# A change to a kernel

A Trainium2 kernel in Tile. Each change is traced through the code before it is run; then its result is given, and at the end why.

## The inputs

From the reference program:

~~~python
D_MODEL = 1024
BATCH = 1
SEQ = 1024
DEPTH = 1
N_META = 16
CHUNK = 64
META_PAD = (-N_META) % CHUNK
DN_HEADS = 8
DN_DK = 128
DN_DV = 128
DN_QK = DN_HEADS * DN_DK
DN_VW = DN_HEADS * DN_DV
DN_CONV = 5
SC_WIDTH = 1024
SC_CONV = 3
D_FF = -(-8 * D_MODEL // (3 * 256)) * 256
RMS_EPS = 1e-6
L2_EPS = 1e-6
SPLIT_SIZES = [DN_QK, DN_QK, DN_VW, DN_VW, 2 * DN_HEADS, 2 * DN_HEADS,
               SC_WIDTH, SC_WIDTH, SC_WIDTH, D_MODEL, D_MODEL]
W_IN_COLS = sum(SPLIT_SIZES)
SPLIT_POINTS = list(np.cumsum(SPLIT_SIZES)[:-1].tolist())
kernel_name = "hybrid_deltanet_shortconv_encoder"
_drawn_inputs = setup_inputs
def setup_inputs(seed: int = 0) -> dict:
    key = jax.random.key(seed)
    ks = jax.random.split(key, 20)
    f32 = jnp.float32
    def nrm(k, shape, scale):
        return jax.random.normal(k, shape, f32) * scale
    x = jax.random.normal(ks[0], (BATCH, SEQ, D_MODEL), f32)
    meta_tokens = nrm(ks[1], (N_META, D_MODEL), 1.0)
    norm1_w = 1.0 + nrm(ks[2], (DEPTH, D_MODEL), 0.02)
    w_in = nrm(ks[3], (DEPTH, D_MODEL, W_IN_COLS), D_MODEL ** -0.5)
    dn_conv_w = nrm(ks[4], (DEPTH, DN_CONV, DN_QK * 2 + DN_VW), DN_CONV ** -0.5)
    A_log = jnp.log(jax.random.uniform(ks[5], (DEPTH, 2, DN_HEADS), f32, 1.0, 16.0))
    dt = jnp.exp(jax.random.uniform(ks[6], (DEPTH, 2, DN_HEADS), f32, np.log(1e-3), np.log(1e-1)))
    dt_bias = dt + jnp.log(-jnp.expm1(-dt))
    dn_norm_w = 1.0 + nrm(ks[7], (DEPTH, DN_DV), 0.02)
    sc_conv_w = nrm(ks[8], (DEPTH, SC_CONV, SC_WIDTH), SC_CONV ** -0.5)
    w_branch_dn = nrm(ks[9], (DEPTH, DN_VW, D_MODEL), DN_VW ** -0.5)
    w_branch_sc = nrm(ks[10], (DEPTH, SC_WIDTH, D_MODEL), SC_WIDTH ** -0.5)
    w_out = nrm(ks[11], (DEPTH, D_MODEL, D_MODEL), D_MODEL ** -0.5)
    norm2_w = 1.0 + nrm(ks[12], (DEPTH, D_MODEL), 0.02)
    w_gate_up = nrm(ks[13], (DEPTH, D_MODEL, 2 * D_FF), D_MODEL ** -0.5)
    w_down = nrm(ks[14], (DEPTH, D_FF, D_MODEL), D_FF ** -0.5)
    final_norm_w = 1.0 + nrm(ks[15], (D_MODEL,), 0.02)
    return {"x": x, "meta_tokens": meta_tokens, "norm1_w": norm1_w, "w_in": w_in,
            "dn_conv_w": dn_conv_w, "A_log": A_log, "dt_bias": dt_bias, "dn_norm_w": dn_norm_w,
            "sc_conv_w": sc_conv_w, "w_branch_dn": w_branch_dn, "w_branch_sc": w_branch_sc,
            "w_out": w_out, "norm2_w": norm2_w, "w_gate_up": w_gate_up, "w_down": w_down,
            "final_norm_w": final_norm_w}
def setup_inputs(seed=0):
    import zlib
    import numpy as np
    out = dict(_drawn_inputs(seed))
    spreads = {}
    factors = {'meta_tokens': 3.73,
     'norm1_w': 2.724,
     'dn_norm_w': 29.639,
     'norm2_w': 13.373,
     'final_norm_w': 8.189}
    for name, (base, spread) in spreads.items():
        noise = np.random.default_rng([zlib.crc32(name.encode()), seed]).standard_normal(out[name].shape)
        drawn = base * np.exp(spread * noise) if base else spread * noise
        out[name] = __import__('jax').numpy.asarray(drawn.astype(out[name].dtype))
    for name, factor in factors.items():
        out[name] = (out[name] * factor).astype(out[name].dtype)
    return out
~~~

## The kernel

This version passes the check below. Parts that the changes do not touch are left out, as marked.

~~~python
from contextlib import ExitStack
import concourse.bass as bass
import concourse.tile as tile
from concourse import mybir
from concourse.masks import make_identity
from concourse._compat import with_exitstack
F32 = mybir.dt.float32
F32R = mybir.dt.float32r
I32 = mybir.dt.int32
AF = mybir.ActivationFunctionType
ALU = mybir.AluOpType
PSUM = bass.MemoryType.PSUM
DRAM = bass.MemoryType.DRAM
P = 128
D = 1024
KT = 8
SEQ = 1024
META = 16
L = SEQ + META
C0 = 48
LP = C0 + L
H = 8
NC = 8
# ... lines 24 to 30 left out
def encoder_layer(ctx: ExitStack, tc: tile.TileContext, x, meta, norm1_w, w_in,
# ... lines 32 to 37 left out
    keep = ctx.enter_context(tc.tile_pool(name="keep", bufs=1))
    keep.tile([P, 24], F32, name="pad")
    wp = ctx.enter_context(tc.tile_pool(name="wp", bufs=2))
    ap_ = ctx.enter_context(tc.tile_pool(name="ap", bufs=1))
    ps = ctx.enter_context(tc.tile_pool(name="ps", bufs=3, space=PSUM))
    dr = ctx.enter_context(tc.tile_pool(name="dr", bufs=1, space=DRAM))
    cnt = {"n": 0}
    def uid(s):
        cnt["n"] += 1
        return f"{s}_{cnt['n']}"
    def s4(n=1024):
        return tp.tile([P, 1024], F32, tag="s4", name=uid("s4"), bufs=4)[:, :n]
    def psm():
        return ps.tile([P, 512], F32, tag="m", name=uid("pm"), bufs=3)
# ... lines 52 to 62 stand in the diff
    def transpose(dst, src, n=P):
        nc.tensor.transpose(dst, src, ident[:n, :n])
# ... lines 65 to 68 left out
    def rawtile(shape):
        raw_slots.append(raw_slots.pop(0))
        pool, tag = raw_slots[-1]
        return pool.tile(shape, F32, tag=tag, name=uid("raw"), bufs=1)
    def wtiles(shape):
        return [wp.tile(shape, F32R, tag=g, name=uid(g), bufs=2) for g in ("wh", "wl")]
# ... lines 75 to 109 left out
    def norm_T(t, rs, hn):
# ... lines 111 to 115 left out
        for g in range(2):
            pt = psany().rearrange("p (k t) -> p k t", k=4)
# ... lines 118 to 129 left out
        b22, t1, t2, t3 = (m[:, :, c] for m in m32)
# ... lines 131 to 135 left out
    def turn_T2(c):
        b21h, b21l = (m[:, :, c].bitcast(F32) for m in mov["B21"])
        t2 = m32[2][:, :, c]
# ... lines 139 to 144 left out
    z_d = [dr.tile([P, SEQ], F32, name=f"z_d{i}") for i in range(H)]
    o_d = [dr.tile([P, SEQ], F32, name=f"o_d{i}") for i in range(KT)]
    xn_d = [dr.tile([P, D], F32, name=f"xn_d{i}") for i in range(KT)]
    cols = keep.tile([P, 25], F32, name="cols")
# ... lines 149 to 157 left out
    d1 = ph1.enter_context(tc.tile_pool(name="d1", bufs=1))
# ... lines 159 to 161 left out
    HOP, TOPE, DEP = 200, 370, 127
# ... lines 163 to 165 left out
    T = {"pe": 0.0, "dve": 0.0, "act": 0.0, "pool": 0.0}
    def on(e, ns, ready=0.0):
        T[e] = max(T[e], ready, T["pe"]) + ns
# ... lines 169 to 172 left out
    def V(n, kind=0):
        return on("dve", (68 + 1.042 * n, 130 + 1.042 * n, 130 + 0.52 * n)[kind])
    def A(n):
        return on("act", 144 + 0.834 * n)
    class Job:
        def __init__(self, gen):
            self.gen, self.ready, self.done, self.spent = gen, T["pe"], False, 0.0
        def step(self):
            t0 = T["dve"]
            r = next(self.gen, "end")
            if r == "end":
                self.done = True
# ... lines 185 to 187 left out
    lanes = {"conv": [], "short": [], "fs": [], "norm": []}
    spent = {"conv": 0.0, "short": 0.0, "fs": 0.0, "norm": 0.0}
    def enqueue(lane, gen):
# ... lines 191 to 193 left out
        lanes[lane].append(j)
        return j
    def force(job):
        for q in lanes.values():
            if job in q:
                while not job.done:
# ... lines 200 to 206 stand in the diff
        a, b = (d1.tile([P, 2, L], F32, tag="kq", name=uid("tt"), bufs=3).rearrange("p a t -> p (a t)")[:, :2048]
                .rearrange("p (k t) -> p k t", k=4) for _ in range(2))
# ... lines 209 to 215 left out
        for name, t, terms in (
# ... lines 217 to 220 left out
            for k in (slice(0, 2), slice(2, 4)):
                x0 = terms[0]
                x0 = x0[0](x0[1], k, x0[2]) if isinstance(x0, tuple) else x0[:, k]
                for op, *y in terms[1:]:
                    y = y[0](y[1], k, y[2]) if len(y) == 3 else y[0][:, k]
                    nc.vector.tensor_tensor(out=t[:, k], in0=x0, in1=y, op=op)
                    V(1024)
# ... lines 228 to 230 left out
    def pump():
        while T["dve"] <= T["pe"] + 700:
# ... lines 233 to 245 left out
            if len(cand) > 1 and "short" in cand:
                cand.remove("short")
            k = min(cand, key=lambda q: spent[q])
            T["dve"] = max(now, lanes[k][0].ready)
            spent[k] += lanes[k][0].step() * WEIGHT[k]
            if lanes[k][0].done:
# ... lines 252 to 266 left out
    def row_buffer():
        if len(raws) >= 3:
# ... lines 269 to 275 stand in the diff
            while st_["rows"] < h0 + hn + 4:
                yield max(T["pe"], T["dve"]) + 300
            for t in (0, 1, 3, 4):
                nc.vector.scalar_tensor_tensor(out=acc, in0=raw[:, h0 + t:h0 + t + hn], scalar=wc[:, t, col:col + 1],
                                               in1=acc, op0=ALU.mult, op1=ALU.add)
                V(hn, 1)
                yield T["dve"] + DEP
            nc.scalar.activation(acc, acc, AF.Silu)
            on("act", 0, T["dve"] + HOP)
            t = A(hn)
        yield t
    def u_qkv(h, i, w):
        st_ = heads[h]
# ... lines 289 to 291 left out
        for ci, (t0, n) in enumerate(QUERY if i == 1 else QCH):
            po = psm()
            yield from dense_steps(po, w, hx, t0, n, sweep=(h == i == ci == 0))
            if raw is None:
                if i == 0:
                    while freed < h - 2:
                        T["pe"] += 100
                        yield
                    st_["kq"] = d1.tile([P, 2, L], F32, tag="kq", name=uid("kq"), bufs=3)
                    st_["vT"] = d1.tile([P, L], F32, tag="vT", name=uid("vT"), bufs=2)
                dst = (st_["kq"][:, 0], st_["kq"][:, 1], st_["vT"])[i]
# ... lines 303 to 307 left out
            nc.scalar.activation(dst[:, t0:t0 + n], po[:, :n], AF.Copy, scale=wc[:, 2, col:col + 1])
# ... lines 309 to 311 left out
            if ci == 1:
                job = enqueue("conv", conv_job(raw, dst, col, sub, META if i == 1 else 0))
                raws.append(job)
        key = ("tk", "tq", "tv")[i]
        def watch():
            return job.done
# ... lines 318 to 324 stand in the diff
            for t in range(1, 3):
                nc.vector.scalar_tensor_tensor(out=yc[:, :512], in0=cx[:, 1 + t + 512 * i:1 + t + 512 * i + 512],
                                               scalar=cols[:, 8 * t + j:8 * t + j + 1], in1=yc[:, :512],
                                               op0=ALU.mult, op1=ALU.add)
                V(512, 1)
                yield T["dve"] + DEP
            nc.sync.dma_start(yc_d[j][:, 512 * i:512 * i + 512], yc[:, :512])
    def u_short(j, i, w):
        st_ = shorts[j]
        if i < 2:
            for t0, n in ((14, 322), (336, 320), (656, 384)):
                po = psm()
                yield from dense_steps(po, w, hx, t0, n)
                if "cx" not in st_:
                    st_["cx"] = row_buffer()
                    nc.gpsimd.memset(st_["cx"][:, 1026:1028], 0.0)
                    raws.append(Job(iter(())))
# ... lines 342 to 345 left out
                else:
                    nc.vector.tensor_tensor(out=sl, in0=po[:, :n], in1=sl, op=ALU.mult)
                    V(n)
            if i == 1:
                st_["yc"] = []
                st_["job"] = enqueue("short", short_job(st_["cx"], j, st_["yc"]))
                raws[st_["ri"]] = st_["job"]
# ... lines 353 to 360 stand in the diff
                po = psm()
                yield from dense_steps(po, w, hx, META + 512 * i2, 512)
                yc = ycs[i2]
                nc.vector.tensor_tensor(out=yc, in0=po, in1=yc, op=ALU.mult)
                V(512)
                nc.sync.dma_start(p_d[j][:, 512 * i2:512 * i2 + 512], yc)
    def u_z(h, w):
        for i in range(2):
            po = psm()
            yield from dense_steps(po, w, hx, META + 512 * i, 512)
            th = half_buffer()[:, :512]
            nc.scalar.activation(th, po, AF.Silu)
            A(512)
            nc.sync.dma_start(z_d[h][:, 512 * i:512 * i + 512], th)
# ... lines 375 to 377 left out
    def fs_job(h, fN, fP):
        for j in range(31):
            n = 31 - j
            r = j // 2 + 1
            tm = dn.tile([P, 136], F32, tag="tm", name=uid("tm"), bufs=1)
            tv = tm[:, :r * n].rearrange("p (r i) -> p r i", r=r)
# ... lines 384 to 397 left out
    lock = {"scan": None}
    def take(who):
        while lock["scan"] is not None:
            yield T["pe"] + 100
        lock["scan"] = who
    def g_decay(h, st_):
        st_["exp"] = {}
        PQ = st_["PQ"] = PQs[h % 2]
# ... lines 406 to 409 left out
        def masked(i):
            nc.vector.tensor_tensor(out=PQ[:, i], in0=PQ[:, i], in1=mask2, op=ALU.add)
            V(256)
        arrived = []
        for i0, i1 in ((0, 6), (6, 8)) if h > 1 else ((0, 8),):
            for i in range(i0, i1):
                while h > 1 and heads[h - 2]["steps"] <= i:
                    yield T["pe"] + 100
                arrived.append(fetch(i))
# ... lines 419 to 423 left out
            yield T["dve"] + HOP
            on("act", LOAD)
            for i in range(i0, i1):
                for d, c in enumerate((i, NC - 1 - i)):
                    hd = d * 8 + h
                    nc.scalar.activation(PQ[:, i, d], PQ[:, i, d], AF.Exp, bias=negG2[:, c, hd:hd + 1])
                    st_["exp"][c, d] = on("act", 295)
            on("act", LOAD)
            yield T["act"]
# ... lines 433 to 442 stand in the diff
        def square(src, dst, p=P):
            jk = dn.tile([P, P], F32, tag="jk", name=uid("jk"))
            nc.scalar.activation(jk[:p], src, AF.Square, accum_out=dst)
            return on("act", 400)
        def tok(c2):
            pt = psd().rearrange("p (c a d) -> p c a d", c=2, a=2)
            for c in range(2):
                for a, s in ((0, kT), (1, qT)):
                    transpose(pt[:, c, a], s[:, cs(2 * c2 + c)])
            return pt, pe(4 * 107)
        pt = psd()
        transpose(pt[:, :P], kT[:, 0:P])
        mm(pt[:, P:P + META], kT[:, 0:P], kT[:, 0:META], start=True, stop=True)
# ... lines 456 to 458 left out
        nc.scalar.copy(kn[:, 8], pt[:, :P])
        A(P)
        square(pt[:META, :P], ssk[:META, 8:9], META)
        Nm = dn.tile([META, META], F32, tag="Nm", name=uid("Nm"), bufs=2)
        st_["Nm"] = Nm
        nc.vector.tensor_tensor(out=Nm, in0=pt[:META, P:P + META], in1=Dm[:, h], op=ALU.mult)
        V(META, 1)
        yield max(T["act"], T["dve"])
        for c2 in range(4):
            pt, t = nxt
# ... lines 469 to 494 left out
        NP = st_["NP"] = NPs[h % 2]
        PQ = st_["PQ"]
# ... lines 497 to 501 left out
        for n, c in enumerate(order):
# ... lines 503 to 515 left out
            both = PQf[:, a:b + 1:b - a]
# ... lines 517 to 536 left out
    def g_inv(h, st_):
        NP = st_["NP"]
# ... lines 539 to 554 left out
        yield V(256) - TOPE + DEP
        nc.vector.transpose(fN.rearrange("p i (s x) -> p i s x", s=2),
                            E.rearrange("p d c i -> p i (d c)").unsqueeze(2).broadcast_to([P, 32, 2, 2 * NC]))
        yield V(1024) - TOPE + DEP
        job = enqueue("fs", fs_job(h, fN, fP))
        while not job.done:
            yield T["pe"] + 100
        XT = dn.tile([P, 2, 512], F32, tag="fN", name=uid("XT"))
        Z = XT[:, 0].rearrange("p (d c i) -> p d c i", d=2, c=NC)
        X64 = XT[:, 1].rearrange("p (c i) -> p c i", c=NC)
# ... lines 565 to 567 left out
        yield V(512) - TOPE + DEP
        W = dn.tile([P, 16, 32], F32, tag="fP", name=uid("W")).rearrange("p (d c) i -> p d c i", d=2)
        nc.vector.transpose(W, Z)
        yield V(512) + HOP - TOPE
        yield from take("inv")
        pairs = ((0, 0, 1), (0, 2, 3), (1, 1, 0), (1, 3, 2))
        T2 = dn.tile([P, NC, 32], F32, tag="T2", name=uid("T2"))
        rows_, turned_ = (W, Z), (Z, W)
# ... lines 576 to 582 stand in the diff
        t = pe(1150)
        for d, b in ((0, 2), (0, 3), (1, 0), (1, 1)):
            diag(d, b)
# ... lines 586 to 593 stand in the diff
                if a in (0, 3):
                    mm(px[B(b), c], rows_[d][B(b), d, c], T2[B(b), c], start=True, stop=True)
# ... lines 596 to 600 left out
        nc.vector.tensor_copy(X64[B(1), :, 0:32], px[B(1)])
        nc.vector.tensor_copy(X64[B(2), :, 32:64], px[B(2)])
        t = on("dve", 920)
# ... lines 604 to 615 stand in the diff
        yield pe(1000)
        nc.scalar.mul(T3, pt, -1.0)
        t = A(512)
# ... lines 619 to 625 stand in the diff
        yield pe(1000)
        nc.scalar.copy(NP[lo, :, 0, hi], pp[lo])
        A(512)
# ... lines 629 to 660 stand in the diff
        yield pe(215)
        w = dn.tile([P, P], F32, tag="w0", name=uid("w"))
        nc.vector.tensor_scalar(out=w, in0=bank[:, 0], scalar1=ce[:, 8, 0:1], scalar2=None, op0=ALU.mult)
        yield V(P, 1)
        mm(bank[:, 1], kn[:, 8], w, start=True, stop=True)
        yield pe(215)
        S0 = dn.tile([P, P], F32, tag="S0", name=uid("S"), bufs=2)
        nc.vector.tensor_copy(S0, bank[:, 1])
        yield V(P, 1)
        S = [S0, None]
        seen = set()
        for i in range(NC):
            cd = (i, NC - 1 - i)
            hd = (h, 8 + h)
            act_ = [d for d in range(2) if S[d] is not None]
            near += i == NEAR
            b1, b2 = newbank(), newbank()
            for d in act_:
                mm(b1[:, d], kT[:, cs(cd[d])], S[d], start=True, stop=True)
            t = pe(215 * len(act_))
            for d in act_:
                mm(b2[:, d], qT[:, cs(cd[d])], S[d], start=True, stop=True)
            pe(215 * len(act_))
            yield t
            r0 = [vS[:, cd[0]], vS[:, cd[1]]]
            for d in act_:
                c = cd[d]
                r0[d] = dn.tile([P, P], F32, tag=f"r{d}", name=uid("r0"))
                nc.vector.scalar_tensor_tensor(out=r0[d], in0=b1[:, d], scalar=negEG[:, c, hd[d]:hd[d] + 1], in1=vS[:, c],
# ... lines 690 to 698 stand in the diff
            w = [None, None]
            v2 = [None, None]
            for d in range(2):
                c = cd[d]
                w[d] = dn.tile([P, P], F32, tag=f"w{d}", name=uid("w"))
                nc.scalar.activation(w[d], b1[:, 2 + d], AF.Copy, scale=ce[:, c, d:d + 1])
                t = A(P)
            for d in range(2):
                c = cd[d]
                v2[d] = dn.tile([P, P], F32, tag=f"v2{d}", name=uid("v2"))
                nc.scalar.activation(v2[d], b1[:, 2 + d], AF.Copy, scale=cc[:, c, d:d + 1])
                A(P)
            yield t
            if i < NC - 1:
                for d in range(2):
                    mm(b1[:, d], kn[:, cd[d]], w[d], start=True, stop=True)
                t = pe(430)
            for d in range(2):
                mm(b2[:, 2 + d], PQ[:, i, d], v2[d], start=True, stop=True)
            t2 = pe(430)
            st_["steps"] = i + 1
            if i < NC - 1:
# ... lines 721 to 730 left out
            else:
                freed += 1
                yield t2
            for d in range(2):
# ... lines 735 to 738 left out
                if d not in act_:
                    nc.scalar.copy(oacc[c], b2[:, 2 + d])
                    A(P)
                    continue
                if first:
                    nc.scalar.activation(oacc[c], b2[:, d], AF.Copy, scale=eg)
                    A(P)
                else:
                    nc.vector.scalar_tensor_tensor(out=oacc[c], in0=b2[:, d], scalar=eg, in1=oacc[c],
                                                   op0=ALU.mult, op1=ALU.add)
                    V(P, 1)
                nc.vector.tensor_tensor(out=oacc[c], in0=b2[:, 2 + d], in1=oacc[c], op=ALU.add)
                V(P)
                if not first:
                    jk = dn.tile([P, P], F32, tag="jk", name=uid("jk"))
# ... lines 754 to 759 stand in the diff
            V(9)
# ... lines 761 to 767 stand in the diff
            yield T["pe"] + 300
# ... lines 769 to 787 stand in the diff
                 for h in range(H) for i, off in enumerate((OK, OQ, OV))]
    fill_units = [(OZ + h * P, lambda w, h=h: u_z(h, w), None, None) for h in range(H)]
    fill_units += [(off + j * P, lambda w, j=j, i=i: u_short(j, i, w), None, i)
                   for j in range(8) for i, off in enumerate((OSC, OSX))]
# ... lines 792 to 798 stand in the diff
    def pick():
        mid = fill_units and fill_units[0][3] == 1
        if qkv_units and qkv_ok() and not (mid and qkv_units[0][3] == 2):
            u = qkv_units.pop(0)
        elif fill_units:
# ... lines 804 to 809 left out
    def split_part(u, i):
        u[3][0] = i + 1
        k = slice(4 * (i // 2), 4 * (i // 2) + 4)
        if i % 2:
            nc.vector.tensor_tensor(out=u[1][1][:, k], in0=u[2][:, k], in1=u[1][0][:, k].bitcast(F32), op=ALU.subtract)
            V(512)
        else:
# ... lines 817 to 823 stand in the diff
            ndec += 1
        h = nnorm
        if h < H and ndec and h < scaled_heads + 3 and not norms and all(k in heads[h] and heads[h][k]() for k in ("tk", "tq")):
            norms.append([g_norm(h, heads[h]), T["dve"] + HOP, h])
            nnorm += 1
        h = nmeta
        if h < H and not metas and heads[h].get("Nm_done"):
            metas.append([g_meta(h, heads[h]), T["dve"] + HOP, h])
            nmeta += 1
        h = ninv
# ... lines 834 to 864 stand in the diff
        warm = st.tile([P, 1], F32, name="warm")
        nc.gpsimd.memset(warm, 0.0)
        nc.scalar.activation(warm, warm, AF.Square)
        baT = d1.tile([P, L], F32, tag="vT", name="baT", bufs=2)[:64]
        wba = st.tile([P, KT, 64], F32R, name="wba")
        raw_ba = st.tile([P, KT, 32], F32, name="wba_raw")
        rows = st.tile([P, 2, P], F32, name="rows")
        wc = c1.tile([P, 5, 24], F32, name="wc")
# ... lines 873 to 879 stand in the diff
            if t == 0:
                nc.sync.dma_start(xs[0][:META], meta)
# ... lines 882 to 884 left out
        def root(t):
            p = size(t)
            nc.scalar.activation(jk[:p], xs[t][:p], AF.Square, scale=RD, accum_out=rss[t][:p, 0:1])
# ... lines 888 to 891 left out
                nc.vector.scalar_tensor_tensor(out=xs[t][:p, c], in0=xs[t][:p, c], scalar=rss[t][:p, 1:2], in1=w1row[:p, c],
                                               op0=ALU.mult, op1=ALU.mult)
# ... lines 894 to 900 stand in the diff
        def part(t, g):
            p = size(t)
            cols_ = slice(C0 + P * t, C0 + P * t + p)
            return banks[t, g], high_tiles[g][:, :, cols_], cols_, p
        def highs(t):
            for g in range(2):
                bank, h_, _, p = part(t, g)
                nc.scalar.copy(h_, bank[:, :, :p])
        def lows(t, g):
            bank, h_, cols_, p = part(t, g)
            for i2, l_ in enumerate(low_tiles[g:1 + 2 * g]):
                k2 = slice(2 * i2, 2 * i2 + l_.shape[1])
                nc.vector.tensor_tensor(out=l_[:, :, cols_], in0=bank[:, k2, :p], in1=h_[:, k2].bitcast(F32), op=ALU.subtract)
        def small_gates(ci):
            t0, n = QCH[ci]
            po = psd()
# ... lines 917 to 922 left out
        def steps(g, n=KT):
# ... lines 924 to 969 left out
        pt = psd()
# ... lines 971 to 1021 left out
        steps(gen0)
        for _ in gen0:
# ... lines 1024 to 1028 left out
        steps(gen1)
        for _ in gen1:
            pass
        small_gates(2)
    beta, negG2, negEG, ed, eGl, eG = (c1.tile([P, 9, 16], F32, name=n) for n in ("beta", "negG2", "negEG", "ed", "eGl", "eG"))
    Dm = c1.tile([META, 8, META], F32, name="Dm")
# ... lines 1035 to 1041 stand in the diff
        nc.sync.dma_start(dtb, dt_bias.rearrange("a b c -> a (b c)").broadcast_to([P, 16]))
        nc.sync.dma_start(alg, A_log.rearrange("a b c -> a (b c)").broadcast_to([P, 16]))
        nc.gpsimd.memset(BA, 0.0)
        gcs = [scratch[:, 1008 + 72 * d:1080 + 72 * d].rearrange("p (h c) -> p h c", h=8) for d in range(2)]
        for gc in gcs:
            nc.gpsimd.memset(gc, 0.0)
        pba = psd()
        pbm = psd()
# ... lines 1050 to 1054 left out
        pv = pba.rearrange("p (c a n) -> p c a n", c=8, a=2)
        nc.scalar.copy(BA[:, 0:8], pv[:, :, 0])
        nc.scalar.copy(BA[:META, 8], pbm[:META, 0:32])
        A(512)
        yield T["act"] + HOP
        nc.vector.tensor_tensor(out=BA[:, 0:8], in0=pv[:, :, 1], in1=BA[:, 0:8], op=ALU.add)
# ... lines 1061 to 1095 left out
        for d in range(2):
            pt = psd().rearrange("p (a n) -> p a n", a=4)
# ... lines 1098 to 1109 left out
            pr = psd()
# ... lines 1111 to 1116 left out
        yield T["act"] + HOP
# ... lines 1118 to 1123 left out
        for h in range(H):
            nc.scalar.activation(Dm[:, h], Dm[:, h], AF.Exp, bias=negG2[:META, 8, h:h + 1])
            A(16)
# ... lines 1127 to 1132 stand in the diff
    def tri(m, diag, up):
        nc.gpsimd.memset(m, 1.0)
# ... lines 1135 to 1148 left out
    meta_inv = [dn.tile([P, P], F32, name=f"meta_inv{i}") for i in range(2)]
# ... lines 1150 to 1152 left out
    decs.append([g_gates(), T["pe"], None])
# ... lines 1154 to 1166 left out
        for n_, _ in enumerate(u[0][1](u[1])):
# ... lines 1168 to 1172 left out
        for _ in g:
            pass
    ph1.close()
    tp = ctx.enter_context(tc.tile_pool(name="tp", bufs=1))
    def big(tag, shape, dtype=F32R):
        return tp.tile(shape, dtype, tag=tag, name=uid(tag))
    mg = [None, None]
    lo, hi = slice(0, 512), slice(512, 1024)
    halves = (lo, hi)
# ... lines 1182 to 1192 left out
    def halved(pr, k, n):
# ... lines 1194 to 1196 left out
        h_, l_ = (pool.tile([P, D], F32R, tag=g, name=uid(g), bufs=2 if g[0] == "w" else 1) for g in tags)
# ... lines 1198 to 1202 left out
    def seven(pairs, X, Y, tok, evict, between, moving={}, snap=snap, last_first=False):
        p1s = u2s = p5s = None
        ready = []
        for n, (key, bank, first) in enumerate((("A", X, True), ("B", Y, True), ("C", X, False), ("D", Y, True),
# ... lines 1207 to 1209 left out
            for k in range(4):
                h_, l_ = ready.pop(0) if ready else halved(pairs[key], k, 512 if key in moving else D)
# ... lines 1212 to 1247 left out
    def g_block(d, key, r, c):
        block(L_(d, key), w_gate["b" if d is gb else "a"], r, c)
# ... lines 1250 to 1258 left out
    yc = s4(SEQ)
    nc.sync.dma_start(yc, yc_d[7])
    for i in range(2):
        po = psany()
        dense(po, w, hx, C0 + META + 512 * i, 512)
        nc.vector.tensor_tensor(out=yc[:, halves[i]], in0=po, in1=yc[:, halves[i]], op=ALU.mult)
        front.pop(0)()
    nc.sync.dma_start(p_d[7], yc)
    for f in front:
# ... lines 1268 to 1274 stand in the diff
    def pieces(n=4):
        return [t[:, halves[i]] for t in (s4() for _ in range(n // 2)) for i in range(2)]
    def evict_gate(dst):
        def evict(r, half, bank, plus):
            for t in range(4):
                if plus is None:
# ... lines 1281 to 1283 left out
                    nc.scalar.activation(x_, bank[t], AF.Tanh, scale=0.5)
                else:
                    x_ = plus[t]
                    add(x_, bank[t], x_)
# ... lines 1288 to 1293 stand in the diff
        [[], [lambda: by_two(sub, L_(gb, "F"), L_(gb, "B"), L_(gb, "C"))], [], [], []],
        [[lambda: (new(ga, "E", "b2"), g_block(ga, "E", 1, 0), t_block(ga, "E", "T3"))], [], [], [], []],
# ... lines 1296 to 1301 left out
    during_ga = [
# ... lines 1303 to 1309 left out
         [lambda: by_two(sub, R_(sc, "E"), R_(sc, "C"), R_(sc, "E"))],
         [lambda: by_two(sub, L_(sc, "C"), L_(sc, "C"), L_(sc, "E"))], []],
# ... lines 1312 to 1317 stand in the diff
    def sc_late():
        PF, PG = sc["F"], sc["G"] = pair("ah0"), pair("ah1")
        p_block(PF[:, :, hi], 1, 1)
        block(PG[:, :, lo], w_bsc, 1, 1)
    def gate_half(src, j, half, ths):
        if j % 2 == 0:
            ths.append(s4())
        th = ths[-1][:, halves[j % 2]]
        nc.sync.dma_start(th, src[j][:, halves[half]])
        return th
    def evict_sc(r, half, bank, plus):
        ths = []
        for t in range(4):
            th = gate_half(tb_d, 4 * r + t, half, ths)
            if mg[r] is None:
                mg[r] = big(("mA", "mB")[r], [P, 4, SEQ], F32)
            x_ = bank[t]
            if plus is not None:
                x_ = plus[t]
                add(x_, bank[t], x_)
            nc.vector.scalar_tensor_tensor(out=mg[r][:, t, halves[half]], in0=th, scalar=1.0, in1=x_,
# ... lines 1339 to 1393 left out
    seven(dn_, bank_d, bank_m, (1, 0), evict_dn, during_dn, last_first=True)
# ... lines 1395 to 1483 left out
        for o_, a, b in ((b11, b12, b11), (b12, b22, b12), (b22, b22, b11), (b21, b21, b22)):
# ... lines 1485 to 1500 left out
    def operands(a, b, k):
        nonlocal step, rings, early
        if step < 2:
            h_, l_ = wtiles([P, D])
        elif step < 4:
            if early is None:
                early = big("mB", [P, 4, D])
            h_, l_ = (early[:, 2 * (step - 2) + i] for i in range(2))
        else:
            if rings is None:
                rings = eighths([ap_.tile([P, 4, D], F32R, tag=f"ah{i}", name=f"ring_h{i}") for i in range(2)]), eighths(low([D]))
            h_, l_ = (r[step % 8] for r in rings)
# ... lines 1513 to 1532 left out
    third = stationary1(2)
# ... lines 1534 to 1537 left out
    p1_2 = [tp.tile([P, 512], F32, tag="t2", name=uid("t2"), bufs=2) for _ in range(2)]
# ... lines 1539 to 1562 left out
            a11, a21 = (tp.tile([P, 512], F32, tag="t2", name=uid("t2"), bufs=2) for _ in range(2))
# ... lines 1564 to 1592 left out
    wfr = big("w2", [P, D], F32)
    nc.sync.dma_start(wfr, final_w.unsqueeze(0).broadcast_to([P, D]))
    rows2 = big("mA", [P, 4, D], F32)
    rows = [s4(D) for _ in range(4)] + [rows2[:, t] for t in range(4)]
    for t in range(KT):
# ... lines 1598 to 1604 stand in the diff
        mm(bank[t], h_[:, c], h_[:, hi], start=first, stop=False)
        mm(bank[t], h_[:, c], l_[:, hi], start=False, stop=False)
        mm(bank[t], l_[:, c], h_[:, hi], start=False, stop=last)
    def accumulate(t, part, po):
        add(rows[t][:, part], po, rows[t][:, part])
    def finish(t, put_off=False):
        ss = keep.tile([P, 4], F32, tag="ss3", name=uid("ss3"), bufs=2)
        r = rows[t]
        o_ = out[t * P:t * P + P]
        if t < 4:
            nc.scalar.activation(junk[:, 0:D], r, AF.Square, scale=RD, accum_out=ss[:, 0:1])
            rsqrt(ss[:, 2:3], ss[:, 0:1], EPS)
            nc.vector.scalar_tensor_tensor(out=r, in0=r, scalar=ss[:, 2:3], in1=wfr, op0=ALU.mult, op1=ALU.mult)
            nc.sync.dma_start(o_, r)
            return
        nc.scalar.activation(junk[:, D:D + 512], r[:, lo], AF.Square, scale=RD, accum_out=ss[:, 1:2])
        rsqrt(ss[:, 2:3], ss[:, 1:2], half_ss[t])
        w_ = hiw[:, (t - 4) * 512:(t - 3) * 512]
        def rest():
            nc.scalar.activation(w_, w_, AF.Copy, scale=ss[:, 2:3])
            nc.sync.dma_start(o_[:, hi], w_)
# ... lines 1626 to 1631 left out
    def half_step(hl, i, first, last):
        h_, l_ = hl
# ... lines 1634 to 1638 left out
    def finish_last(kept, put_off):
        r, o_ = rows[7], out[7 * P:8 * P]
# ... lines 1641 to 1654 left out
    for n, (a, b, bank) in enumerate((("A11", "B11", bank_x), ("A12", "B21", bank_y), ("S2", "T2", bank_x), ("S1", "T1", bank_y),
                                      ("S3", "T3", bank_x), ("S4", "B22", bank_y), ("A22", "T4", bank_x))):
# ... lines 1657 to 1693 left out
def kernel(**inputs):
# ... lines 1695 to 1700 left out
    for name in _INS:
        a = _np.ascontiguousarray(inputs[name])
        arrays[f"in_{name}_dram"] = a
        args.append(nc.dram_tensor(f"in_{name}_dram", a.shape, mybir.dt.from_np(a.dtype), kind="ExternalInput").ap())
    args.append(nc.dram_tensor("out_0_dram", (1, SEQ, D), F32, kind="ExternalOutput").ap())
# ... lines 1706 to 1709 left out
~~~

## The check

Each version is built for the chip and then run in the instruction-level simulator with its race detector on. The run must end, and the outputs must be finite and agree with the reference within bounds. A version can fail by a data race, a semaphore race, a deadlock, NaN or inf, wrong values, a read of memory that it has not written, or a refusal by the build. The simulator fills memory that was never written with NaN and refuses most reads of bytes that still belong to an earlier tile. Tile gives a tile its slot at its first write; tiles of one tag take their slots in the order in which the code first writes them, while other ready work may be reordered; a deadlock over slots is found when the kernel is built.

## Change 1, to the kernel above

~~~diff
--- before.py
+++ after.py
@@ -52,11 +52,13 @@
     def psd():
         return ps.tile([P, 512], F32, tag="e", name=uid("pe"), bufs=2)
     def pss():
-        return ps.tile([P, 512], F32, tag="d", name=uid("pd"), bufs=3)
+        return ps.tile([P, 512], F32, tag="d", name=uid("pd"), bufs=2)
+    def psv():
+        return ps.tile([P, 512], F32, tag="v", name=uid("pv"), bufs=1)
     rot = {"i": 0}
     def psany():
         rot["i"] += 1
-        return (psm, psm, psm, psd, psd, pss, pss, pss)[rot["i"] % 8]()
+        return (psm, psm, psm, psd, psd, pss, pss, psv)[rot["i"] % 8]()
     ident = keep.tile([P, P], F32, name="ident")
     make_identity(nc, ident)
     mm = nc.tensor.matmul
@@ -200,7 +202,7 @@
                     while not q[0].done:
                         q[0].step()
                     q.pop(0)
-    WEIGHT = {"conv": 1.0, "short": 1.0, "fs": 0.33, "norm": 0.1}
+    WEIGHT = {"conv": 1.0, "short": 1.0, "fs": 4.0, "norm": 0.1}
     rest = []
     t_h = {n: dr.tile([P, 4, 512], F32, name=f"sum_{n}") for n in ("T1", "T2", "T3", "T4")}
     def block_sums():
@@ -269,7 +271,9 @@
             force(raws[-3])
         return d1.tile([P, 1044], F32, tag="ra", name=uid("ra"), bufs=3)
     def half_buffer():
-        return d1.tile([P, 520], F32, tag="rb", name=uid("rb"), bufs=3)
+        return d1.tile([P, 512], F32, tag="rb", name=uid("rb"), bufs=1)
+    def conv_buffer():
+        return d1.tile([P, 512], F32, tag="yb", name=uid("yb"), bufs=1)
     def conv_job(raw, dst, col, st_, first):
         for h0, hn in ((first, 520 - first), HALF[1]):
             acc = dst[:, h0:h0 + hn]
@@ -318,7 +322,7 @@
         st_[key] = watch
     def short_job(cx, j, ycs):
         for i in range(2):
-            yc = half_buffer()
+            yc = conv_buffer()
             ycs.append(yc)
             nc.scalar.activation(yc[:, :512], cx[:, 1 + 512 * i:513 + 512 * i], AF.Copy, scale=cols[:, j:j + 1])
             yield A(512)
@@ -353,8 +357,8 @@
             else:
                 st_["ri"] = len(raws) - 1
         else:
-            force(st_["job"])
-            ycs = [half_buffer()[:, :512] for _ in range(2)]
+            force(shorts[-1]["job"])
+            ycs = [half_buffer(), conv_buffer()]
             for i2 in range(2):
                 nc.sync.dma_start(ycs[i2], yc_d[j][:, 512 * i2:512 * i2 + 512])
             for i2 in range(2):
@@ -433,10 +437,10 @@
     def g_norm(h, st_):
         kq = st_["kq"]
         kT, qT = kq[:, 0], kq[:, 1]
-        small = dn.tile([P, 9, 12], F32, tag="small", name=uid("small"), bufs=3)
+        small = dn.tile([P, 9, 11], F32, tag="small", name=uid("small"), bufs=3)
         st_["small"] = small
-        ssk, ssq, rk2, ssk1, y, _, sk = (small[:, :, i] for i in range(7))
-        cc, ce = small[:, :, 7:9], small[:, :, 9:11]
+        ssk, ssq, rk2, ssk1, y, sk = (small[:, :, i] for i in range(6))
+        cc, ce = small[:, :, 6:8], small[:, :, 8:10]
         nc.gpsimd.memset(small, 1.0)
         kn = dn.tile([P, 9, P], F32, tag="kn", name=uid("kn"), bufs=3)
         st_["kn"] = kn
@@ -576,7 +580,7 @@
         def diag(d, b):
             nc.scalar.copy(NP[B(b), :, d, B(b)], rows_[d][B(b), d])
             on("act", 415)
-        pt = pss()[:, :256].rearrange("p (c i) -> p c i", c=NC)
+        pt = psv()[:, :256].rearrange("p (c i) -> p c i", c=NC)
         for c in range(NC):
             for d, a, b in pairs:
                 mm(pt[B(b), c], NP[B(a), c, d, B(b)], turned_[d][B(a), d, c], start=True, stop=True)
@@ -586,8 +590,7 @@
         yield t
         nc.scalar.mul(T2, pt, -1.0)
         yield A(256)
-        pp = pss()[:, :256].rearrange("p (c i) -> p c i", c=NC)
-        px = pss()[:, :256].rearrange("p (c i) -> p c i", c=NC)
+        pp, px = (b()[:, :256].rearrange("p (c i) -> p c i", c=NC) for b in (psv, psm))
         for c in range(NC):
             for d, a, b in pairs:
                 mm(pp[B(a), c], T2[B(b), c], rows_[d][B(b), d, c], start=True, stop=True)
@@ -604,12 +607,13 @@
         for d, a, b in pairs:
             nc.scalar.copy(NP[B(a), :, d, B(b)], pp[B(a)])
             on("act", 375)
+        t = max(t, T["act"] + HOP)
         for b in (2, 3):
             diag(1, b)
-        yield max(t, T["act"] + HOP - 1400)
+        yield t
         lo, hi = slice(0, 64), slice(64, 128)
         T3 = XT[:, 0].rearrange("p (c i) -> p c i", c=NC)
-        pt = pss().rearrange("p (c i) -> p c i", c=NC)
+        pt = psv().rearrange("p (c i) -> p c i", c=NC)
         for c in range(NC):
             mm(pt[hi, c], NP[lo, c, 0, hi], X64[lo, c], start=True, stop=True)
             mm(pt[lo, c], NP[hi, c, 1, lo], X64[hi, c], start=True, stop=True)
@@ -619,7 +623,7 @@
         for b in (0, 1):
             diag(0, b)
         yield t
-        pp = pss().rearrange("p (c i) -> p c i", c=NC)
+        pp = psv().rearrange("p (c i) -> p c i", c=NC)
         for c in range(NC):
             mm(pp[lo, c], T3[hi, c], NP[hi, c, 0, hi], start=True, stop=True)
             mm(pp[hi, c], T3[lo, c], NP[lo, c, 1, lo], start=True, stop=True)
@@ -629,32 +633,34 @@
         nc.scalar.copy(NP[hi, :, 1, lo], pp[hi])
         yield A(512) + HOP
         lock["scan"] = None
-    def g_scan(h, st_):
-        nonlocal freed, near, scaled_heads
-        kq, vT, small, kn, NP, PQ = (st_[k] for k in ("kq", "vT", "small", "kn", "NP", "PQ"))
-        kT, qT = kq[:, 0], kq[:, 1]
-        ssk, ssq, rk2, ssk1, y, _, sk = (small[:, :, i] for i in range(7))
-        cc, ce = small[:, :, 7:9], small[:, :, 9:11]
-        sso = small[:, :, 11]
-        vS = dn.tile([P, 9, P], F32, tag="vS", name=uid("vS"))
-        yield from take("scan")
-        def newbank():
-            return pss().rearrange("p (a n) -> p a n", a=4)
-        for grp in ((8, 0, 7), (1, 2, 3), (4, 5, 6)):
-            pt = newbank()
+    def vbank():
+        return psv().rearrange("p (a n) -> p a n", a=4)
+    def g_vals(h, st_):
+        vT, sk = st_["vT"], st_["small"][:, :, 5]
+        for grp, free in (((8, 3, 4), 5), ((2, 5, 1), 7), ((6, 0, 7), 8)):
+            while h and heads[h - 1].get("steps", 0) < free:
+                yield T["pe"] + 100
+            yield from take("vals")
+            pt = vbank()
             for i, c in enumerate(grp):
                 transpose(pt[:, i], vT[:, 0:P] if c == 8 else vT[:, cs(c)])
             yield pe(330)
             for i, c in enumerate(grp):
                 nc.scalar.activation(vS[:, c], pt[:, i], AF.Copy, scale=sk[:, c:c + 1])
                 A(P)
-        lock["scan"] = None
-        yield T["act"] + HOP - 1000
-        while not (st_.get("inverted") and st_.get("learned")):
-            yield T["pe"] + 100
-        yield from take("scan")
+            lock["scan"] = None
+            yield T["act"] + HOP
+    def g_scan(h, st_):
+        nonlocal freed, near
+        kq, small, kn, NP, PQ = (st_[k] for k in ("kq", "small", "kn", "NP", "PQ"))
+        kT, qT = kq[:, 0], kq[:, 1]
+        cc, ce = small[:, :, 6:8], small[:, :, 8:10]
+        sso = small[:, :, 10]
+        st_["steps"] = 0
+        def newbank():
+            return pss().rearrange("p (a n) -> p a n", a=4)
         Pm = st_["Pm"]
-        O = dn.tile([P, NC, P], F32, tag="o", name=uid("o"))
+        O = st_["O"] = dn.tile([P, NC, P], F32, tag="o", name=uid("o"), bufs=2)
         oacc = [O[:, c] for c in range(NC)]
         bank = newbank()
         mm(bank[:, 0], Pm, vS[:, 8], start=True, stop=True)
@@ -690,9 +696,6 @@
                                                op0=ALU.mult, op1=ALU.add)
                 t = V(P, 1)
             yield t
-            if i == NC - 1:
-                zT = vS[:, 0:NC]
-                nc.sync.dma_start(zT, z_d[h].rearrange("p (c t) -> p c t", c=NC))
             for d in range(2):
                 mm(b1[:, 2 + d], NP[:, cd[d], d], r0[d], start=True, stop=True)
             yield pe(430)
@@ -754,6 +757,11 @@
                     nc.scalar.activation(jk, oacc[c], AF.Square, accum_out=sso[:, c:c + 1])
                     on("act", 310)
             yield t
+    def g_out(h, st_):
+        nonlocal scaled_heads
+        small, O = st_["small"], st_["O"]
+        ssq, y, sso = (small[:, :, i] for i in (1, 4, 10))
+        oacc = [O[:, c] for c in range(NC)]
         def norm():
             nc.vector.tensor_scalar(out=ssq, in0=ssq, scalar1=EPS, scalar2=EPS * P, op0=ALU.add, op1=ALU.mult)
             nc.vector.scalar_tensor_tensor(out=sso, in0=sso, scalar=1.0 / P, in1=ssq, op0=ALU.mult, op1=ALU.add)
@@ -761,7 +769,6 @@
             V(9)
             rsqrt(y, sso)
             yield T["dve"] + DEP
-        lock["scan"] = None
         yield T["act"] + HOP
         job = enqueue("norm", norm())
         while not job.done:
@@ -769,19 +776,21 @@
         yield T["dve"] + 2300
         for c4 in range(2):
             oT = O[:, 4 * c4:4 * c4 + 4]
-            pt = newbank()
             for c in range(4):
                 nc.scalar.activation(oacc[4 * c4 + c], oacc[4 * c4 + c], AF.Copy, scale=y[:, 4 * c4 + c:4 * c4 + c + 1])
                 t = A(P)
             scaled_heads += c4
             yield t
+            yield from take("out")
+            pt = vbank()
             for c in range(4):
                 transpose(pt[:, c], oacc[4 * c4 + c])
             yield pe(430)
-            nc.vector.scalar_tensor_tensor(out=oT, in0=pt, scalar=cols[:, 24:25], in1=zT[:, 4 * c4:4 * c4 + 4],
-                                           op0=ALU.mult, op1=ALU.mult)
-            V(512, 1)
+            nc.scalar.activation(oT, pt, AF.Copy, scale=cols[:, 24:25])
+            t = A(512)
+            lock["scan"] = None
             nc.sync.dma_start(o_d[h][:, c4 * 512:(c4 + 1) * 512].rearrange("p (c t) -> p c t", c=4), oT)
+            yield t
     heads = [dict() for _ in range(H)]
     shorts = [dict() for _ in range(8)]
     qkv_units = [(off + h * P, lambda w, h=h, i=i: u_qkv(h, i, w), h, i)
@@ -792,7 +801,7 @@
     fill_units += [(OSB + j * P, lambda w, j=j: u_short(j, 2, w), None, None) for j in range(7)]
     NEAR = 1
     done = freed = near = scaled_heads = 0
-    decs, norms, metas, invs, scans = [], [], [], [], []
+    decs, norms, metas, invs, vals, scans, outs = [], [], [], [], [], [], []
     def qkv_ok():
         h, i = qkv_units[0][2:]
         return h < near + 3 and (i < 2 or h < nscan + 2)
@@ -817,7 +826,7 @@
             nc.scalar.copy(u[1][0][:, k], u[2][:, k])
             A(512)
     def start_streams():
-        nonlocal ndec, nnorm, nmeta, ninv, nscan
+        nonlocal ndec, nnorm, nmeta, ninv, nvals, nscan, nout
         h = ndec
         if h < H and h < freed + 3 and not decs and (h < 2 or "steps" in heads[h - 2]):
             decs.append([g_decay(h, heads[h]), T["dve"] + HOP, h])
@@ -834,31 +843,39 @@
         if h < H and not invs and heads[h].get("normed"):
             invs.append([g_inv(h, heads[h]), T["dve"] + HOP, h])
             ninv += 1
+        h = nvals
+        if h < H and not vals and heads[h].get("sk") and "tv" in heads[h] and heads[h]["tv"]():
+            vals.append([g_vals(h, heads[h]), T["dve"] + HOP, h])
+            nvals += 1
         h = nscan
-        if h < H and not scans and heads[h].get("sk") and "tv" in heads[h] and heads[h]["tv"]():
-            scans.append([g_scan(h, heads[h]), T["dve"] + HOP, h])
+        if h < H and not scans and all(heads[h].get(k) for k in ("inverted", "learned", "valued")):
+            scans.append([g_scan(h, heads[h]), T["pe"], h])
             nscan += 1
             if nscan == H:
                 rest.append(block_sums())
+        h = nout
+        if h < H and not outs and heads[h].get("scanned"):
+            outs.append([g_out(h, heads[h]), T["pe"], h])
+            nout += 1
     def run_streams():
         nonlocal done
         again = True
         while again:
             again = False
-            for q in (scans, invs, metas, norms, decs):
+            for q in (scans, vals, invs, metas, outs, norms, decs):
                 if q and q[0][1] <= T["pe"]:
                     again = True
                     r = next(q[0][0], None)
                     if r is None:
                         h = q.pop(0)[2]
-                        if q is scans:
-                            done += 1
-                        elif q is not decs:
-                            heads[h]["inverted" if q is invs else "learned" if q is metas else "normed"] = True
+                        done += q is outs
+                        for q_, what in ((scans, "scanned"), (vals, "valued"), (invs, "inverted"), (metas, "learned"), (norms, "normed")):
+                            if q is q_:
+                                heads[h][what] = True
                     else:
                         q[0][1] = r
             start_streams()
-    ndec = nnorm = nmeta = ninv = nscan = 0
+    ndec = nnorm = nmeta = ninv = nvals = nscan = nout = 0
     ph1.enter_context(tc.manual_schedule())
     with tc.tile_pool(name="st", bufs=1) as st:
         w1row = st.tile([P, D], F32, name="w1row")
@@ -873,7 +890,7 @@
         xs = [st.tile([P, D], F32, name=f"xr{t}") for t in range(9)]
         jk = st.tile([P, D], F32, name="jk_first")
         rss = [st.tile([P, 2], F32, name=f"rs{t}") for t in range(9)]
-        banks = {}
+        banks, turns = {}, {"i": 0}
         def size(t):
             return P if t < 8 else META
         def load(t):
@@ -894,7 +911,9 @@
         def turned(t):
             p = size(t)
             for g in range(2):
-                bank = banks[t, g] = (psd() if g and t < 2 else pss()).rearrange("p (k t) -> p k t", k=4)
+                third = psd if g and t < 2 else (pss, pss, psv)[turns["i"] % 3]
+                turns["i"] += third is not psd
+                bank = banks[t, g] = third().rearrange("p (k t) -> p k t", k=4)
                 for k in range(4):
                     kk = 4 * g + k
                     transpose(bank[:, k, :p], xs[t][:p, kk * P:(kk + 1) * P], p)
@@ -1035,7 +1054,7 @@
     grow = dr.tile([8, 9, 2, P], F32, name="grow")
     def g_gates():
         small_v = lambda: on("dve", 240)
-        scratch = dn.tile([P, 9, P], F32, tag="vS", name=uid("scratch")).rearrange("p a b -> p (a b)")
+        scratch = vS.rearrange("p a b -> p (a b)")
         BA = scratch[:, 0:288].rearrange("p (c n) -> p c n", c=9)
         a_, e_, z_, z2, sr = (scratch[:, 288 + 144 * i:432 + 144 * i].rearrange("p (c n) -> p c n", c=9) for i in range(5))
         dtb, alg = (c1.tile([P, 16], F32, name=n) for n in ("dtb", "alg"))
@@ -1127,6 +1146,7 @@
             if h % 2:
                 yield T["act"]
     dn = ph1.enter_context(tc.tile_pool(name="dn", bufs=1))
+    vS = dn.tile([P, 9, P], F32, name="vS")
     NPs, PQs = ([dn.tile([P, NC, 2, P], F32, name=f"{n}{i}") for i in range(2)] for n in ("NP", "PQ"))
     tris = NPs[0].rearrange("p c d i -> p (c d) i")
     mask2 = c1.tile([P, 2, P], F32, name="mask2")
@@ -1268,7 +1288,7 @@
         f()
     raw_slots.extend((tp, f"raw{i}") for i in range(2))
     bank_m = [psm(), psm(), psm(), psd()]
-    bank_d = [psd(), pss(), pss(), pss()]
+    bank_d = [psd(), pss(), pss(), psv()]
     def states(r, half):
         c = slice(C0 + META + 512 * half, C0 + META + 512 * half + 512)
         return lambda k: tuple(x[4 * r + k][:, c] for x in hx)
@@ -1288,6 +1308,14 @@
                     nc.scalar.activation(x_, x_, AF.Tanh, scale=0.5)
                 nc.sync.dma_start(dst[4 * r + t][:, halves[half]], x_)
         return evict
+    def times_z(j):
+        o_ = big("w2", [P, D], F32)
+        nc.sync.dma_start(o_, o_d[j])
+        for h_ in halves:
+            z_ = tp.tile([P, 512], F32, tag="t2", name=uid("t2"), bufs=2)
+            nc.sync.dma_start(z_, z_d[j][:, h_])
+            nc.vector.tensor_tensor(out=o_[:, h_], in0=o_[:, h_], in1=z_, op=ALU.mult)
+        nc.sync.dma_start(o_d[j], o_)
     during_gb = [
         [[], [], [], [], []],
         [[lambda: (new(ga, "A", "b0"), g_block(ga, "A", 0, 0))], [], [], [], []],
@@ -1312,6 +1340,8 @@
         [[lambda: (new(sc, "B", "b1"), block(L_(sc, "B"), w_bsc, 0, 1), p_block(R_(sc, "B"), 1, 0))],
          [lambda: by_two(add, R_(sc, "C"), R_(sc, "E"), R_(sc, "A"))],
          [lambda: by_two(add, L_(sc, "D"), L_(sc, "C"), L_(sc, "A"))], [], []]]
+    for j in range(H):
+        during_gb[1 + j // 2][2 + 2 * (j % 2)].append(lambda j=j: times_z(j))
     for d, X, Y, dst, during in ((gb, bank_m, bank_d, tb_d, during_gb), (ga, bank_d, bank_m, ta_d, during_ga)):
         seven(d, X, Y, (0, 1), evict_gate(dst), during, {"A": states(0, 0), "B": states(1, 0), "F": states(1, 1)},
               lambda n: pieces())
@@ -1598,7 +1628,7 @@
         nc.sync.dma_start(rows[t], xn_d[t])
     hiw, junk = (t.rearrange("p k c -> p (k c)") for t in (big("b1", [P, 4, 512], F32), big("b2", [P, 4, 512], F32)))
     us = big("b3", [P, 4, 512], F32)
-    bank_x, bank_y = [psm(), psm(), psm(), psd()], [psd(), pss(), pss(), pss()]
+    bank_x, bank_y = [psm(), psm(), psm(), psd()], [psd(), pss(), pss(), psv()]
     def tile_step(bank, hl, t, first, last):
         h_, l_ = hl
         c = slice(t * P, t * P + P)
~~~

### Trace

1. Hunks in order.
- PSUM: tag "d" 3→2 slots, new tag "v" with 1; `psany` rotation ends in `psv`.
- `WEIGHT["fs"]` 4.0: emission order only.
- `half_buffer` becomes [P,512], "rb", bufs=1; new `conv_buffer`, "yb", bufs=1; `short_job` uses it.
- `u_short` third part: `force(shorts[-1]["job"])`, `ycs = [half_buffer(), conv_buffer()]`.
- `small` 12→11 columns, indices shifted.
- `g_inv`: `pt` and `pp` from `psv`, `px` from `psm`; one yield time.
- `g_scan` split into `g_vals` (writes `vS`, bank "v", lock), `g_scan` (no lock, `O` bufs=2) and `g_out`; the `zT` load is removed.
- Stream bookkeeping for `vals` and `outs`.
- `turned` rotates `pss, pss, psv`.
- `vS` is one persistent tile, also the scratch of `g_gates`.
- `bank_d` and `bank_y` end in `psv`; `times_z` multiplies `o_d[j]` by `z_d[j]` inside `during_gb`.

2. PSUM total. "m" 3 + "e" 2 + "d" 2 + "v" 1 = 8 tiles of [P,512] fp32, 2 KiB each. The Trainium skill, "PSUM — Partial Sum Buffer", gives 8 banks of 2 KiB per partition, so it fits exactly. `bank_m` + `bank_d` hold m,m,m,e and e,d,d,v: each tag at its slot count.

3. SBUF. `d1`: "rb" was 3×2080 = 6240 B; "rb" plus "yb" is 4096 B, 2144 B less. `dn`: `O` gains a slot, +4096 B; `small` shrinks 3×32 B, padded. Net growth is about 1.8 KiB. `tp` reuses tags "w2" and "t2" at shapes they already have. The pool totals cannot be formed from the printed lines.

4. `small` columns. New map: ssk 0, ssq 1, rk2 2, ssk1 3, y 4, sk 5, cc 6:8, ce 8:10, sso 10. `g_vals` reads `[:, :, 5]` = sk; `g_out` takes `(1, 4, 10)` = ssq, y, sso. `nc.gpsimd.memset(small, 1.0)` writes all of it first. Lines 469 to 494 are left out; the printed uses agree.

5. Does `g_vals(h)` overwrite a `vS` chunk that scan h−1 has yet to read? Step i reads `vS[:, i]` and `vS[:, 7−i]`, through the `scalar_tensor_tensor` or, for an inactive d, through `r0[d]` in `mm(b1[:, 2 + d], ...)`. Both come before `st_["steps"] = i + 1`.
- Chunk 8: read at the start by `mm(bank[:, 0], Pm, vS[:, 8], ...)`.
- Chunks 3, 4: last read at i=4, steps=5; `free` is 5.
- Chunks 2, 5: last at i=5; chunk 1: i=1 and i=6, steps=7; `free` is 7.
- Chunk 6: i=6; chunks 0, 7: i=0 and i=7, steps=8; `free` is 8.

Each write is traced after the last read, and Tile orders it behind. All nine chunks are written before `"valued"` lets `g_scan(h)` start. For h=0 the scratch use matters: `g_vals(0)` needs `sk` from `g_norm(0)`, which needs `ndec`, and `not decs` holds `ndec` at 0 until `g_gates` has ended. `g_gates` runs only after `vS` is bound.

6. Tag "v" in phase one. Every user holds `lock["scan"]` from allocation to the traced reader.
- `g_inv`: `pt` is read by `nc.scalar.mul(T2, pt, -1.0)` before `pp` is taken. `pp` is read by the `nc.scalar.copy(NP[B(a), :, d, B(b)], pp[B(a)])` loop before the second `pt`. That one is read into `T3` before the last `pp`, which is copied out before the unlock.
- `g_vals` and `g_out` unlock after their ScalarE reads.

No PE write waits on a reader that is behind it on the PE queue. `g_out` reads PSUM from ScalarE with a [P,1] scale, a legal operand, and its transposes read `oacc` before `oT` is overwritten.

7. `px` from "m" (3 slots). A dense `po` may be open across `dense_steps` yields. One open `po` plus `px` is two live tiles; the slot `px` takes belongs to a tile three allocations back. While `g_inv` runs, units run one at a time and trace their `po` reader before the next `po`. `px`'s copies follow one PE delay later, before three more dense groups could be traced.

8. Tag "d" with 2 slots, used by `g_scan` alone. `bank` takes slot 0, `b1` at i=0 slot 1, `b2` slot 0 after `tensor_copy(S0, bank[:, 1])`. From i=1, `b1` reuses the old `b1`, whose readers (`r0`, `w`, `v2`, state update) are traced in the prior trip; `b2` reuses the old `b2`, read by the `oacc` loop. At i=7 and the next head, `bank` follows `b2` of i=7 by parity: 17 allocations per head, so head 1's `bank` reuses `b1` of i=7, already read.

9. `O` bufs=2. `O(h+2)` needs `O(h)` released by `g_out(h)`'s final DMA. No gate is printed for this directly. `g_norm(h')` needs `h' < scaled_heads + 3`, which allows scan h+2 with `scaled_heads` = h. However `g_out(h)` starts at once on `"scanned"` and runs a few microseconds, while scan h+1 is a full eight trips, so it is traced long before. It closes by emission timing.

10. `conv_buffer` with one slot. In `short_job`, tile i=0 is written, updated and sent by `dma_start(yc_d[j]...)` before tile i=1 is taken. Jobs of the lane step in order from `lanes[k][0]`. The third part could collide with an open job, so `force(shorts[-1]["job"])` drains the lane. The `OSB` units come after all `OSC`/`OSX` units in `fill_units`, so `shorts[7]["job"]` exists, and forcing it steps every earlier job: all `yc_d` are written. `yc_d[7]` is covered too.

11. Third part, j=0..6. Both loads are issued on sync; `ycs[0]` needs the "rb" tile of j−1 (or `u_z`'s `th`) released by a DMA traced earlier, and `ycs[1]` likewise for "yb". Both releases precede the loads in trace order. `half_buffer()[:, :512]` in `u_z` still fits.

12. `turned`. Allocations: (0,0) d, (0,1) e, (1,0) d, (1,1) e, (2,0) v, (2,1) d, (3,0) d, (3,1) v. The old ring of three reused a slot every third allocation. New: the counter-3 tile (d) reuses counter 0, counter 4 reuses 1, counter 5 (v) reuses 2. The distance stays three. `psany` has the same property over its eight entries.

13. `times_z`. Indices: j=0 → [1][2], j=1 → [1][4], j=7 → [4][4]. Inner lists have five entries; rows 0 to 2 are printed, the rest left out; `seven` has more than four products. All `o_d` and `z_d` are written in phase one. The read, multiply and write back of `o_d[j]` go through a DRAM tile that Tile tracks. The product `pt·cols·z` equals the old one. Whether "w2" or "t2" is held live by `halved` across these hooks, and where `o_d` is next read, lies in lines left out; the `dn_` product comes after both gate products.

14. Weighing. No printed line shows a certain fault. The riskiest new access is `g_vals`' write of shared `vS`, closed by `while h and heads[h - 1].get("steps", 0) < free` with thresholds 5, 7, 8. Possible faults remain: a slot deadlock on "w2" or "o", then SBUF space from the second `O` slot. The forecast is a pass.

Verdict before the run: it passes the check (chance of passing: 70 in 100).

### Result

The version passed the check.

## Why change 1 passed

A near version failed with a data race:

~~~text
PsumBankConflict: PSUM bank conflict (core 0): PE WRITE(pv_279_2347) and the earlier PE WRITE(pv_279_2347) both use PSUM bank 7, partitions 32-63, and nothing orders them: the earlier instruction is PE instruction #1103 and engine PE is only synchronized with PE instructions through #1080. PSUM collision: two Tensor Engine matmuls from different row tiles (stationary operands at SBUF partitions 32 and 0, tiling mode 32x32) write the same PSUM bank quadrant (partitions 32-63 and 32-63) without ordering. The PE array runs different row tiles of one tiling mode concurrently; on trn2 this is NRT error 1004 (PSUM_COLLISION) at 4 or more fp32 columns per matmul and silently wrong sums at 1-2 colum [cut]
~~~

From that version to this one:

~~~diff
--- before.py
+++ after.py
@@ -591,6 +591,5 @@
         nc.scalar.mul(T2, pt, -1.0)
         yield A(256)
-        both = psv().rearrange("p (a c i) -> p a c i", a=2, c=NC)
-        pp, px = both[:, 0], both[:, 1]
+        pp, px = (b()[:, :256].rearrange("p (c i) -> p c i", c=NC) for b in (psv, psm))
         for c in range(NC):
             for d, a, b in pairs:
~~~

The weak spot is the 32×32 product loop in `g_inv`, once tag "v" has one slot. `pp, px = (... for b in (psv, psm))` keeps the two outputs in different banks. In the earlier kernel, two separate `pss()` tiles did this.

Take `B` (not printed) as 32-partition blocks. `mm(pp[B(a), c], T2[B(b), c], ...)` writes quadrants 0, 2, 1, 3 from stationary partitions 32, 96, 0, 64. `mm(px[B(b), c], rows_[d][B(b), d, c], ...)` runs for `a in (0, 3)` and writes quadrants 1 and 2 from partitions 32 and 64. With separate banks, each quadrant is written by one row tile.

The near version's `pp, px = both[:, 0], both[:, 1]` put both outputs in one bank. Partitions 32-63 then take writes from stationary partitions 32 and 0, as the message reports, likely `px` for (0, 0, 1) and `pp` for (1, 1, 0). Partitions 64-95 would clash too, 96 against 64 (not run).

The rule, from the message and the Trainium skill, "PSUM — Partial Sum Buffer": different row tiles of one tiling mode must not write one bank quadrant unordered. These writes have 32 columns, so error 1004 applies. That page also quotes AWS barring row tiles from a whole bank, which is stricter than the message. `pp` alone mixes row tiles across quadrants, and the simulator pass does not settle that on the chip.

The trace in hindsight. No step decided it on the real risk. Step 7 tested `px` from "m" for slots only and never asked which row tiles write which quadrant. Steps 5 and 8 closed real risks with correct counts.

Step 6, "Every user holds `lock["scan"]`", is false: `turned` takes `psv` without the lock.

Step 8, "used by `g_scan` alone", is false as well: `turned` takes `pss` too, and so do `psany`, `bank_d` and `bank_y`. Its count of allocations per head still holds.

Step 13, "rows 0 to 2 are printed", is false: rows 0 to 3 are printed, and rows 4 to 6 are left out.

Steps 4 and 13 rested on left-out lines; steps 7 and 9 rested on guessed emission timing. The pass settles the doubts of step 14 for this build: no slot deadlock on "w2" or "o", and the second `O` slot fits in SBUF.

To carry over. When a change reassigns or merges PSUM tiles that small tiled matmuls write, list each matmul's output quadrant and stationary start partition. In one tiling mode, two start partitions must not write one bank quadrant unordered: separate banks are one cure, an explicit order another.
